# A change to a kernel

A Trainium2 kernel in raw Bass. Each change is traced through the code before it is run; then its result is given, and at the end why.

## The inputs

From the reference program:

~~~python
D_MODEL = 1024
BATCH = 1
SEQ = 256
DEPTH = 2
D_MIX = D_MODEL
SSM_WIDTH = D_MIX // 2
SSM_CH = 16
SSM_GROUPS = SSM_WIDTH // SSM_CH
SSM_STATE = 64
GM_WIDTH = D_MIX - SSM_WIDTH
GM_HEADS = 4
GM_HEAD_DIM = GM_WIDTH // GM_HEADS
GM_CHUNK = 128
D_FF = ((8 * D_MODEL // 3 + 127) // 128) * 128
IN_COLS = SSM_WIDTH + 2 * GM_WIDTH
EPS = 1e-6
DT_MIN = 1e-3
DT_MAX = 1e-1
kernel_name = "hybrid_s5_gmlp_macaron"
_drawn_inputs = setup_inputs
def setup_inputs(seed: int = 0) -> dict:
    key = jax.random.key(seed)
    ks = jax.random.split(key, 26)
    f32 = jnp.float32
    nrm = lambda k, shape, scale: scale * jax.random.normal(k, shape, f32)
    gain = lambda k, shape: 1.0 + 0.05 * jax.random.normal(k, shape, f32)
    n_idx = jnp.arange(SSM_STATE, dtype=f32)
    return {
        "x": jax.random.normal(ks[0], (BATCH, SEQ, D_MODEL), f32),
        "norm_ffn1": gain(ks[1], (DEPTH, D_MODEL)),
        "ffn1_w_in": nrm(ks[2], (DEPTH, D_MODEL, 2 * D_FF), D_MODEL ** -0.5),
        "ffn1_w_out": nrm(ks[3], (DEPTH, D_FF, D_MODEL), D_FF ** -0.5),
        "norm_mix": gain(ks[4], (DEPTH, D_MODEL)),
        "mix_w_in": nrm(ks[5], (DEPTH, D_MODEL, IN_COLS), D_MODEL ** -0.5),
        "ssm_a_re": -0.5 + nrm(ks[6], (DEPTH, SSM_GROUPS, SSM_STATE), 0.01),
        "ssm_a_im": math.pi * n_idx + nrm(ks[7], (DEPTH, SSM_GROUPS, SSM_STATE), 0.01),
        "ssm_log_dt": jax.random.uniform(ks[8], (DEPTH, SSM_GROUPS), f32,
                                         math.log(DT_MIN), math.log(DT_MAX)),
        "ssm_b_re": nrm(ks[9], (DEPTH, SSM_GROUPS, SSM_STATE, SSM_CH), (2 * SSM_CH) ** -0.5),
        "ssm_b_im": nrm(ks[10], (DEPTH, SSM_GROUPS, SSM_STATE, SSM_CH), (2 * SSM_CH) ** -0.5),
        "ssm_c_re": nrm(ks[11], (DEPTH, SSM_GROUPS, SSM_CH, SSM_STATE), (2 * SSM_STATE) ** -0.5),
        "ssm_c_im": nrm(ks[12], (DEPTH, SSM_GROUPS, SSM_CH, SSM_STATE), (2 * SSM_STATE) ** -0.5),
        "ssm_d": nrm(ks[13], (DEPTH, SSM_GROUPS, SSM_CH), 1.0),
        "ssm_glu_w": nrm(ks[14], (DEPTH, SSM_GROUPS, SSM_CH, 2 * SSM_CH), SSM_CH ** -0.5),
        "ssm_glu_b": nrm(ks[15], (DEPTH, SSM_GROUPS, 2 * SSM_CH), 0.02),
        "gm_v_gain": gain(ks[16], (DEPTH, GM_WIDTH)),
        "gm_w_s": nrm(ks[17], (DEPTH, GM_HEADS, GM_CHUNK, GM_CHUNK), 0.5 * GM_CHUNK ** -0.5),
        "gm_b_s": 1.0 + nrm(ks[18], (DEPTH, GM_HEADS, GM_CHUNK), 0.1),
        "gain_ssm_out": gain(ks[19], (DEPTH, SSM_WIDTH)),
        "gain_gm_out": gain(ks[20], (DEPTH, GM_WIDTH)),
        "mix_w_out": nrm(ks[21], (DEPTH, D_MIX, D_MODEL), D_MIX ** -0.5),
        "norm_ffn2": gain(ks[22], (DEPTH, D_MODEL)),
        "ffn2_w_in": nrm(ks[23], (DEPTH, D_MODEL, 2 * D_FF), D_MODEL ** -0.5),
        "ffn2_w_out": nrm(ks[24], (DEPTH, D_FF, D_MODEL), D_FF ** -0.5),
        "norm_final": gain(ks[25], (D_MODEL,)),
    }
def setup_inputs(seed=0):
    import zlib
    import numpy as np
    out = dict(_drawn_inputs(seed))
    spreads = {}
    factors = {'ssm_a_re': 200.0,
     'ssm_glu_b': 2.83,
     'gm_v_gain': 5.142,
     'norm_ffn2': 2.919,
     'ssm_a_im': 26.688,
     'ssm_log_dt': 26.976,
     'ssm_b_re': 35.792,
     'ssm_b_im': 36.144,
     'ssm_c_re': 36.472,
     'ssm_c_im': 36.96}
    for name, (base, spread) in spreads.items():
        noise = np.random.default_rng([zlib.crc32(name.encode()), seed]).standard_normal(out[name].shape)
        drawn = base * np.exp(spread * noise) if base else spread * noise
        out[name] = __import__('jax').numpy.asarray(drawn.astype(out[name].dtype))
    for name, factor in factors.items():
        out[name] = (out[name] * factor).astype(out[name].dtype)
    return out
~~~

## The kernel

This version passes the check below. Parts that the changes do not touch are left out, as marked.

~~~python
import math
from contextlib import ExitStack
import numpy as np
import concourse.bass as bass
from concourse import mybir
F32 = mybir.dt.float32
F32R = mybir.dt.float32r
I32 = mybir.dt.int32
ALU = mybir.AluOpType
ACT = mybir.ActivationFunctionType
AXX = mybir.AxisListType.X
DEPTH, L, D, P = 2, 256, 1024, 128
FF = 2816
KT = D // P
FT = FF // P
NB = KT // 2
G, CH, ST = 32, 16, 64
NQ = G // 2
T = 4
NC = L // T
HEADS = 4
EPS = 1e-6
RAW, RING = 3, 3
FFN_CH = FT + FT // 2
MIX0 = FFN_CH
FFN2 = MIX0 + 10
CHUNKS = FFN2 + FFN_CH
HALVES = 2 * CHUNKS
# ... lines 29 to 34 stand in the diff
    return l * HALVES + h + 1 + RING
def slot_free_count(l, h):
    first = {0: 2, 1: 3, 2: 1}
    return l * HALVES + (first[h] if h in first else h - RING + 1 + RING)
def raw_free_count(l, c):
    first = {0: 6, 1: 2, 2: 4}
    return l * HALVES + (first[c] if c in first else 2 * c + 2)
def build(nc, a, out):
    stack = ExitStack()
    with stack:
        def sb(name, shape, dt=F32):
            return stack.enter_context(nc.sbuf_tensor(name, shape, dt))
        def sem(name):
            return stack.enter_context(nc.semaphore(name))
# ... lines 49 to 51 left out
        gw = sb("gw", [P, NQ, 2, P])
        u_blk = sb("u_blk", [P, NQ, 2, 32])
        t1 = sb("t1", [P, NQ, NC])
        t2 = sb("t2", [P, NQ, NC])
        t3 = sb("t3", [P, NQ, NC])
        ug = sb("ug", [P, 2, 512])
        vg = sb("vg", [P, 2, 512])
        vn = sb("vn", [P, 2, 512])
# ... lines 60 to 64 left out
        h_re = sb("h_re", [P, NQ, NC + 1])
        h_im = sb("h_im", [P, NQ, NC + 1])
        pad = sb("pad", [P, (10240 - 8 * NQ * (NC + 1)) // 4])
        raw = sb("raw", [P, RAW, 2048])
        w_hi = sb("w_hi", [P, RING, 1024], F32R)
        w_lo = sb("w_lo", [P, RING, 1024], F32R)
        x = sb("x", [P, KT, L])
        x_hi = sb("x_hi", [P, KT, L], F32R)
        x_lo = sb("x_lo", [P, KT, L], F32R)
# ... lines 74 to 76 left out
        cosn = sb("cosn", [P, NQ, NC])
        sinn = sb("sinn", [P, NQ, NC])
        decay = sb("decay", [P, NQ, NC])
        gw_c = sb("gw_c", [32, NQ, 2, 32])
        ws_raw = sb("ws_raw", [P, HEADS, P])
        ws_p = sb("ws_p", [P, HEADS, P])
        ws_t = ws_raw
        vgain = sb("vgain", [P, 512])
        vg_row = sb("vg_row", [1, 512])
        ident = sb("ident", [P, P])
# ... lines 87 to 94 stand in the diff
        hid = up_s
        xs2 = sb("xs2", [P, 3, L])
# ... lines 97 to 118 left out
        vms = sb("vms", [P, 8])
        vrs = sb("vrs", [P, 8])
# ... lines 121 to 123 left out
        bank = [stack.enter_context(nc.psum_tensor(f"bank{i}", [P, 512], F32)) for i in range(4)]
        acc = stack.enter_context(nc.psum_tensor("acc", [P, NB, 512], F32))
# ... lines 126 to 129 left out
        x_full, gain_full = sem("x_full"), sem("gain_full")
        stored = sem("stored")
        hi_done, lo_done, half_done = sem("hi_done"), sem("lo_done"), sem("half_done")
        gu_read, gate_done, silu_done = sem("gu_read"), sem("gate_done"), sem("silu_done")
        hid_done, hhi_done, hlo_done = sem("hid_done"), sem("hhi_done"), sem("hlo_done")
        acc_done, x_done = sem("acc_done"), sem("x_done")
        xhi_done, xlo_done = sem("xhi_done"), sem("xlo_done")
        sqa_done, diag_done, row_done, rb_done = sem("sqa_done"), sem("diag_done"), sem("row_done"), sem("rb_done")
        sq_done, ssq_done, ms_done, rstd_done = sem("sq_done"), sem("ssq_done"), sem("ms_done"), sem("rstd_done")
        const_done, zero_done, gain_t, gain_done = sem("const_done"), sem("zero_done"), sem("gain_t"), sem("gain_done")
        gain_cp = sem("gain_cp")
        pool_chain = sem("pool_chain")
        pe_held, pool_held, sp_held, act_held = sem("pe_held"), sem("pool_held"), sem("sp_held"), sem("act_held")
        small_done, w1_done, prep_mm, prep_ev = sem("small_done"), sem("w1_done"), sem("prep_mm"), sem("prep_ev")
        msb_done, ktw_done, tables_done, gw_done = sem("msb_done"), sem("ktw_done"), sem("tables_done"), sem("gw_done")
        ku_done = sem("ku_done")
        zs_done, u_done, e_done, rot_done, turn_done = sem("zs_done"), sem("u_done"), sem("e_done"), sem("rot_done"), sem("turn_done")
        scan_done, un_done, state_done = sem("scan_done"), sem("un_done"), sem("state_done")
        v_done, vsq_done, vss_done, vms_done, vrs_done, vn_done = (
            sem("v_done"), sem("vsq_done"), sem("vss_done"), sem("vms_done"), sem("vrs_done"), sem("vn_done"))
        ug_done, s_done, gm_done = sem("ug_done"), sem("s_done"), sem("gm_done")
        y_done, yg_done, z_done, zb_done, tanh_done, o_done, yt_done = (
            sem("y_done"), sem("yg_done"), sem("z_done"), sem("zb_done"), sem("tanh_done"), sem("o_done"), sem("yt_done"))
        oss_done, oms_done, ors_done, on_done, yT_done = (
            sem("oss_done"), sem("oms_done"), sem("ors_done"), sem("on_done"), sem("yT_done"))
# ... lines 155 to 160 stand in the diff
        def x_fin(k):
            return (t1, t2)[k // 4][:].rearrange("p q n -> p (q n)")[:, (k % 4) * L:(k % 4) * L + L]
        def spread(ap, n):
            return ap.unsqueeze(2).broadcast_to([ap.shape[0], ap.shape[1], n])
        block = stack.enter_context(nc.Block())
        @block.sync
        def _(sp):
# ... lines 168 to 181 left out
            def load_down(l, c, it, w_out, k2):
                src = w_out[l, bass.ds(k2 * 2 * P, 2 * P), :].rearrange("(t p) m -> p t m", p=P)
                load(l, c, it, src, lambda r: r.rearrange("p (t m) -> p t m", t=2))
            def load_ffn(l, c0, w_in, w_out):
# ... lines 186 to 195 left out
                with sp.Fori(0, 3) as it:
                    for k in range(3):
                        load_down(l, c0 + FT + 2 + k, it, w_out, it * 3 + 2 + k)
# ... lines 199 to 205 stand in the diff
                small(sraw[:, 2:34], a["ssm_d"][l].rearrange("(q g) c -> q (g c)", g=2))
# ... lines 207 to 241 left out
            sp.wait_ge(stored, 2 * T * 16)
        @block.tensor
        def _(pe):
            mm = nc.tensor.matmul
            def split_ready(l, h, it=0):
                pe.wait_ge(lo_done, l * HALVES + h + 1 + 6 + it * 6)
            def three(o, hi_a, lo_a, hi_b, lo_b, first, last):
# ... lines 249 to 268 stand in the diff
                for m in range(KT):
                    w = slice(m * P, m * P + P)
# ... lines 271 to 315 left out
            def prep_group(l, it, g):
# ... lines 317 to 324 left out
                for q in range(4):
                    for r in range(2):
                        ins = mm(bank[2][:, q * 32:(q + 1) * 32],
                                 w1[:, r, q].rearrange("p s g c -> p (s g c)"),
                                 cw[:, r, bass.ds(n * 4 + q, 1), 0, :, :].rearrange("p q g c -> p (q g c)"),
                                 start=r == 0, stop=r == 1)
# ... lines 331 to 338 stand in the diff
                    prep_small(l)
                up_chunk(l, c0 + 3, 0, ffn_i, 3)
# ... lines 341 to 367 left out
            def in_half(l, k, half, banks):
# ... lines 369 to 371 left out
                for k2 in range(2):
                    kt = (k % 2) * 4 + half * 2 + k2
                    if k < 2:
                        pe.wait_ge(xlo_done, l * 32 + 8 + kt + 1)
                    w = slice(k2 * 512, k2 * 512 + 512)
                    for hh in range(2):
                        t = slice(hh * P, hh * P + P)
                        last = three(bank[banks[hh]][:, :], x_hi[:, kt, t], x_lo[:, kt, t],
                                     w_hi[:, s, w], w_lo[:, s, w], kt == 0, kt == KT - 1)
                last.then_inc(half_done, 1)
# ... lines 382 to 388 stand in the diff
                    for h in range(2):
# ... lines 390 to 392 left out
                if b < NB - 1:
# ... lines 394 to 402 stand in the diff
                in_chunk(l, 0, (0, 1))
# ... lines 404 to 415 left out
                in_half(l, 2, 1, (2, 3))
# ... lines 417 to 422 stand in the diff
                for q in range(NQ):
                    o = bank[q // 8][:, (q % 8) * NC:(q % 8 + 1) * NC]
# ... lines 425 to 428 left out
                    ins = mm(o, cw[:, 1, q, 1:T + 1].rearrange("p j g c -> p (j g c)"), h_im[:, q, 0:NC],
# ... lines 430 to 440 stand in the diff
                            for h in range(2):
# ... lines 442 to 473 stand in the diff
            norm_sum(DEPTH * 12 + 4)
            pe.wait_ge(fin_x, KT)
            for h in range(2):
                for k in range(KT):
                    src = x_fin(k)[:, h * P:h * P + P]
# ... lines 479 to 481 left out
        def _(act):
            A = nc.scalar.activation
            def split_half(l, h, it=0):
                c = h // 2
                s = c % RAW
                if h % 2 == 0:
                    act.wait_ge(raw_full[s], (l * RAW_USES[s] + c // RAW + 1 + it) * 32)
                act.wait_ge(half_done, slot_free_count(l, h) + it * 6)
                A(w_hi[:, h % RING, :], raw[:, s, (h % 2) * 1024:(h % 2) * 1024 + 1024],
                  ACT.Copy).then_inc(hi_done, 1)
            def split(l, c, it=0):
                split_half(l, 2 * c, it)
                split_half(l, 2 * c + 1, it)
# ... lines 495 to 510 left out
            def hidden(l, ffn_i, f, it=None):
                n = l * 2 * FT + ffn_i * FT + f + 1 + (0 if it is None else it * 3)
                act.wait_ge(gate_done, n)
                A(gate_s[:, :], gate_s[:, :], ACT.Silu).then_inc(silu_done, 1)
                act.wait_ge(hid_done, n)
                if it is None:
                    dst = h_hi[:, f, :]
                else:
                    dst = h_hi[:, bass.ds(it * 3 + f, 1), :].rearrange("p a c -> p (a c)")
                A(dst, hid[:, :], ACT.Copy).then_inc(hhi_done, 1)
# ... lines 521 to 523 left out
            def prep_group(l, it, g):
# ... lines 525 to 527 left out
                act.sem_inc(act_held, 1)
                for k in range(2):
# ... lines 530 to 545 stand in the diff
                    A(cd[:, 0, 0].rearrange("p q c -> p (q c)"), bank[3][:, 0:256], ACT.Copy)
                    A(cd[:, 0, 1].rearrange("p q c -> p (q c)"), bank[3][:, 256:512], ACT.Copy,
# ... lines 548 to 567 stand in the diff
                        prep_group(l, it, 0)
# ... lines 569 to 571 left out
                        prep_group(l, it, 1)
# ... lines 573 to 592 stand in the diff
                norm_in(l, 1, MIX0 + 1)
                split(l, MIX0 + 2)
                act.wait_ge(rstd_done, l * 3 + 2)
                act.wait_ge(half_done, half_count(l, 2 * MIX0 + 3))
                for h in range(2):
                    A(zs(h), bank[h][:, :], ACT.Copy, scale=rstd_c[:, h:h + 1]).then_inc(zs_done, 1)
# ... lines 599 to 607 left out
                act.wait_ge(half_done, half_count(l, 2 * MIX0 + 11))
                for h in range(2):
                    A(ug[:, h, :], bank[h][:, :], ACT.Gelu_apprx_tanh, scale=rstd_c[:, h:h + 1]).then_inc(ug_done, 1)
                def row_sums(src, n):
# ... lines 612 to 628 stand in the diff
                split(l, MIX0 + 8)
                split(l, MIX0 + 9)
# ... lines 631 to 633 left out
            for b in range(NB):
                act.wait_ge(x_done, DEPTH * 12 + b + 1)
                if b > 1:
                    act.wait_ge(sq_done, DEPTH * 12 + b - 1)
                A(xsq[b % 2][:, :], x[:, 2 * b:2 * b + 2, :].rearrange("p k c -> p (k c)"),
                  ACT.Square).then_inc(sqa_done, 1)
# ... lines 640 to 652 stand in the diff
                    ALU.mult, ALU.subtract).then_inc(xlo_done, 1)
            def residual(l, b, accs, last_half, scale):
                if b < NB - 1:
                    dve.wait_ge(acc_done, l * ACCS + accs + b + 1)
                else:
                    dve.wait_ge(half_done, half_count(l, last_half))
# ... lines 659 to 674 left out
            def hidden(l, ffn_i, c0, f, it=None):
                step = 0 if it is None else it
                n = l * 2 * FT + ffn_i * FT + f + 1 + step * 3
                dve.wait_ge(half_done, half_count(l, 2 * (c0 + f) + 1) + step * 6)
                if f == 0:
                    dve.wait_ge(rb_done, l * 2 + ffn_i + 1)
                o = bank[f % 3]
                TT(gate_s[:, :], o[:, 0:L], rstd[:, :], ALU.mult).then_inc(gate_done, 1)
                dve.wait_ge(hlo_done, n)
                TT(up_s[:, :], o[:, L:2 * L], rstd[:, :], ALU.mult).then_inc(gu_read, 1)
                dve.wait_ge(silu_done, n)
                dve.wait_ge(gu_read, n + 3)
                TT(hid[:, :], gate_s[:, :], up_s[:, :], ALU.mult).then_inc(hid_done, 1)
                dve.wait_ge(hhi_done, n)
                if it is None:
                    hi, lo = h_hi[:, f, :], h_lo[:, f, :]
                else:
                    r = bass.ds(it * 3 + f, 1)
                    hi, lo = (t[:, r, :].rearrange("p a c -> p (a c)") for t in (h_hi, h_lo))
                TT(lo, hid[:, :], hi.bitcast(F32), ALU.subtract).then_inc(hlo_done, 1)
            def ffn(l, ffn_i, c0):
# ... lines 696 to 712 stand in the diff
                for k in range(2):
                    split(l, c0 + 30 + k)
                if ffn_i == 0:
                    dve.wait_ge(msb_done, l + 1)
# ... lines 717 to 722 left out
            dve.sem_inc(lo_done, 6)
            dve.sem_inc(hlo_done, 1)
            dve.sem_inc(gu_read, 3)
            nc.vector.memset(x[:, :, :], 0.0).then_inc(zero_done, 1)
# ... lines 727 to 734 stand in the diff
                split(l, MIX0)
                residual_norm(l, 1, ACC_FFN, 2 * MIX0 - 1, 0.5)
# ... lines 737 to 745 left out
                dve.wait_ge(tables_done, l + 1)
                dve.wait_ge(ku_done, l + 1)
                TT(t1[:, :, :], e_re, cosn[:, :, :], ALU.mult).then_inc(rot_done, 1)
# ... lines 749 to 755 stand in the diff
                                             0.0, ALU.mult, ALU.add).then_inc(scan_done, 1)
                dve.wait_ge(turn_done, l * 2 + 2)
# ... lines 758 to 776 stand in the diff
                    for i in range(HEADS):
# ... lines 778 to 783 stand in the diff
                for i in range(HEADS):
                    w = slice(i * P, i * P + P)
                    STT(vg[:, :, w], bank[2 + i // 2][:, (i % 2) * L:(i % 2) * L + L].rearrange("p (h d) -> p h d", h=2),
                        sv[:, 96 + i:97 + i], ug[:, :, w], ALU.add, ALU.mult).then_inc(gm_done, 1)
# ... lines 788 to 794 left out
                def out_split(first, n):
                    for i in range(4):
                        k = first + i
                        src = turned[n][i // 2][:, (i % 2) * L:(i % 2) * L + L]
                        g = gain[:, 24 + k:25 + k]
                        dve.wait_ge(yT_done, l * 4 + 2 * n + i // 2 + 1)
                        TS(x_hi[:, k, :], src, g, None, ALU.mult).then_inc(yh_done, 1)
# ... lines 802 to 815 stand in the diff
                    q = slice(8 * hf, 8 * hf + 8)
                    STT(t3[:, q, :], t2[:, q, :], 1.0, t3[:, q, :], ALU.add, ALU.mult).then_inc(o_done, 1)
                dve.wait_ge(o_done, l * 2 + 2)
# ... lines 819 to 828 stand in the diff
                ffn(l, 1, FFN2)
            for b in range(NB):
# ... lines 831 to 837 stand in the diff
            for h in range(2):
# ... lines 839 to 843 left out
        def _(pool):
            steps = [0]
            def link(ins):
                steps[0] += 1
                ins.then_inc(pool_chain, 1)
                pool.wait_ge(pool_chain, steps[0])
# ... lines 850 to 857 left out
            def copy(o, i):
                link(nc.gpsimd.tensor_copy(o, i))
            def inv_sqrt(o, m, done):
                n = neg_half[:, 0:1]
                ins = nc.gpsimd.tensor_tensor(o, m, n.broadcast_to([P, m.shape[1]]), ALU.pow)
                ins.then_inc(done, 1)
            def squares(l, n):
                for b in range(NB):
                    pool.wait_ge(sqa_done, l * 12 + 4 * n + b + 1)
                    lo, hi = xsq[b % 2][:, 0:L], xsq[b % 2][:, L:2 * L]
                    if b == 0:
                        ins = nc.gpsimd.tensor_tensor(xs2[:, 0, :], lo, hi, ALU.add)
                    else:
                        tt(xs2[:, 1, :], lo, hi, ALU.add)
                        ins = nc.gpsimd.tensor_tensor(xs2[:, 0, :], xs2[:, 0, :], xs2[:, 1, :], ALU.add)
# ... lines 873 to 882 left out
            def S(i, n=1):
                return sc[:, i:i + n, :].rearrange("p i q -> p (i q)")
# ... lines 885 to 890 left out
            def exp(o, arg):
# ... lines 892 to 899 left out
                horner(p, r, [1 / 5040, 1 / 720, 1 / 120, 1 / 24, 1 / 6, 0.5, 1.0, 1.0])
# ... lines 901 to 914 stand in the diff
            for t in (w1, cw, kt_w):
                v = t[:].rearrange(("p a b c d e -> p (a b c d e)" if len(t.shape) == 6 else "p a b c -> p (a b c)"))
                link(nc.gpsimd.memset(v, 0.0))
            restart()
            with pool.Fori(0, DEPTH) as l:
# ... lines 920 to 998 left out
                for i in range(T + 1):
# ... lines 1000 to 1002 left out
                    for g2 in range(2):
                        rows = slice(ST * g2, ST * g2 + ST)
# ... lines 1005 to 1013 left out
                cmul4 = [four(cr), four(ci)]
# ... lines 1015 to 1027 stand in the diff
                        n *= 2
                        if n < NC:
# ... lines 1030 to 1037 stand in the diff
                        pool.sem_inc(pool_held, 1)
                    for g2 in range(2):
                        rows = slice(ST * g2, ST * g2 + ST)
                        dst = w1[rows, :, :, :, g2, :].rearrange("p r q s c -> p (r q s) c")
                        ins = nc.gpsimd.tensor_copy(dst, bp[rows, i].rearrange("p r q s c -> p (r q s) c"))
                        if g2:
                            ins.then_inc(w1_done, 1)
                            pool.wait_ge(w1_done, l * 4 + i + 1)
                            pool.sem_inc(pool_held, 1)
# ... lines 1047 to 1053 stand in the diff
                   spread(sv[96:128, 48:64], 32), ALU.mult)
# ... lines 1055 to 1083 stand in the diff
                squares(l, 2)
                pool.wait_ge(ms_done, l * 3 + 3)
# ... lines 1086 to 1088 left out
            pool.wait_ge(ms_done, DEPTH * 3 + 1)
# ... lines 1090 to 1103 left out
~~~

## The check

Each version is built for the chip and then run in the instruction-level simulator with its race detector on. The run must end, and the outputs must be finite and agree with the reference within bounds. A version can fail by a data race, a semaphore race, a deadlock, NaN or inf, wrong values, a read of memory that it has not written, or a refusal by the build. The simulator fills memory that was never written with NaN and refuses most reads of bytes that still belong to an earlier tile.

## Change 1, to the kernel above

~~~diff
--- before.py
+++ after.py
@@ -29,6 +29,9 @@
 RAW_USES = [len([c for c in range(CHUNKS) if c % RAW == s]) for s in range(RAW)]
 ACCS = 3 * (2 * FT + 8)
 ACC_FFN, ACC_MIX = 3 * FT, 3 * FT + 3 * 8
+GAIN_FIN = 3 * KT * DEPTH
+GAIN_OUT = GAIN_FIN + KT
+GAINS = GAIN_OUT + 2 * 4 * DEPTH
 PREP = 8
 LOADS = 22
 def half_count(l, h):
@@ -87,8 +90,8 @@
         ones = sb("ones", [P, P])
         neg_half = sb("neg_half", [P, 1])
         neg_one = sb("neg_one", [P, 1])
-        gain_rows = ws_p[0:DEPTH * 32 + 8, 0, :]
-        gains = sb("gains", [P, DEPTH * 32 + 8])
+        gain_rows = ws_p[0:GAINS, 0, :]
+        gains = sb("gains", [P, GAINS])
         gain = sb("gain", [P, 32])
         gate_s = sb("gate_s", [P, L])
         up_s = sb("up_s", [P, L])
@@ -155,6 +158,7 @@
         fin_x, fin_t, fin_y = sem("fin_x"), sem("fin_t"), sem("fin_y")
         yh_done = sem("yh_done")
         turned = ((acc[:, 0, :], acc[:, 1, :]), (bank[2][:, :], bank[3][:, :]))
+        z_bank = ((bank[2], bank[3]), (bank[0], bank[1]))
         fin_banks = ((bank[0][:, :], bank[1][:, :]), (acc[:, 0, :], acc[:, 1, :]))
         def zs(h):
             return (t1, t2)[h][:].rearrange("p q n -> p (q n)")[:, 0:512]
@@ -199,7 +203,7 @@
             def small(dst, src):
                 sp.dma_start(dst, src).then_inc(small_full, 16)
             def load_small(l):
-                sp.wait_ge(const_done, 1)
+                sp.wait_ge(const_done, 2)
                 small(spk[:, 0, :], a["ssm_a_re"][l].rearrange("(q g) p -> q (g p)", g=2))
                 small(spk[:, 1, :], a["ssm_a_im"][l].rearrange("(q g) p -> q (g p)", g=2))
                 small(sraw[:, 0:2], a["ssm_log_dt"][l].rearrange("(q g) -> q g", g=2))
@@ -249,20 +253,23 @@
                 mm(o, hi_a, hi_b, start=first, stop=False)
                 mm(o, hi_a, lo_b, start=False, stop=False)
                 return mm(o, lo_a, hi_b, start=False, stop=last)
+            def up_half(l, c, it, ffn_i, f, half):
+                if half == 0:
+                    pe.wait_ge(gu_read, l * 2 * FT + ffn_i * FT + max(f + 1, 3) + it * 3)
+                o = bank[f % 3]
+                h = 2 * c + half
+                s = h % RING
+                split_ready(l, h, it)
+                for k in range(KT):
+                    if c in (0, FFN2) and half == 0:
+                        pe.wait_ge(xlo_done, l * 32 + (24 if c else 0) + k + 1)
+                    w = slice(k * P, k * P + P)
+                    last = three(o[:, half * L:half * L + L], w_hi[:, s, w], w_lo[:, s, w],
+                                 x_hi[:, k, :], x_lo[:, k, :], k == 0, k == KT - 1)
+                last.then_inc(half_done, 1)
             def up_chunk(l, c, it, ffn_i, f):
-                pe.wait_ge(gu_read, l * 2 * FT + ffn_i * FT + max(f + 1, 3) + it * 3)
-                o = bank[f % 3]
                 for half in range(2):
-                    h = 2 * c + half
-                    s = h % RING
-                    split_ready(l, h, it)
-                    for k in range(KT):
-                        if c in (0, FFN2) and half == 0:
-                            pe.wait_ge(xlo_done, l * 32 + (24 if c else 0) + k + 1)
-                        w = slice(k * P, k * P + P)
-                        last = three(o[:, half * L:half * L + L], w_hi[:, s, w], w_lo[:, s, w],
-                                     x_hi[:, k, :], x_lo[:, k, :], k == 0, k == KT - 1)
-                    last.then_inc(half_done, 1)
+                    up_half(l, c, it, ffn_i, f, half)
             def down_half(l, h, it, hi_b, lo_b, first, last):
                 s = h % RING
                 split_ready(l, h, it)
@@ -331,8 +338,9 @@
                 ins.then_inc(prep_mm, 1)
             def ffn(l, ffn_i, c0):
                 up_chunk(l, c0, 0, ffn_i, 0)
+                up_half(l, c0 + 1, 0, ffn_i, 1, 0)
                 norm_sum(l * 12 + 8 * ffn_i + 4)
-                up_chunk(l, c0 + 1, 0, ffn_i, 1)
+                up_half(l, c0 + 1, 0, ffn_i, 1, 1)
                 norm_row(l, ffn_i)
                 up_chunk(l, c0 + 2, 0, ffn_i, 2)
                 if ffn_i == 0:
@@ -382,7 +390,9 @@
             def in_chunk(l, k, banks):
                 for half in range(2):
                     in_half(l, k, half, banks)
-            pe.wait_ge(const_done, 2)
+            pe.wait_ge(const_done, 1)
+            pe.wait_ge(gain_full, 16 * 6)
+            nc.tensor.transpose(bank[3][:, 0:GAINS], gain_rows[:, :], ident[0:GAINS, 0:GAINS]).then_inc(gain_t, 1)
             pe.wait_ge(x_full, 16 * 2 * T)
             for b in range(NB):
                 for k in range(2):
@@ -394,9 +404,7 @@
                     ins.then_inc(acc_done, 1)
                 else:
                     ins.then_inc(half_done, RING)
-            pe.wait_ge(gain_full, 16 * (5 * DEPTH + 1))
-            nr = DEPTH * 32 + 8
-            nc.tensor.transpose(bank[3][:, 0:nr], gain_rows[:, :], ident[0:nr, 0:nr]).then_inc(gain_t, 1)
+            pe.wait_ge(const_done, 2)
             pe.wait_ge(gain_done, 1)
             with pe.Fori(0, DEPTH) as l:
                 ffn(l, 0, 0)
@@ -417,6 +425,11 @@
                 in_chunk(l, 3, (2, 3))
                 in_chunk(l, 4, (0, 1))
                 in_chunk(l, 5, (0, 1))
+                pe.wait_ge(vn_done, l * 8 + 8)
+                for i in range(HEADS):
+                    ins = mm(bank[2 + i // 2][:, (i % 2) * L:(i % 2) * L + L], ws_t[:, i, :],
+                             vn[:, :, i * P:(i + 1) * P], start=True, stop=True)
+                ins.then_inc(s_done, 1)
                 pe.wait_ge(ug_done, l * 2 + 2)
                 pe.wait_ge(state_done, l * 2 + 2)
                 pe.wait_ge(ktw_done, l * 10 + 10)
@@ -430,11 +443,6 @@
                              start=False, stop=True)
                     if q % 8 == 7:
                         ins.then_inc(y_done, 1)
-                pe.wait_ge(vn_done, l * 8 + 8)
-                for i in range(HEADS):
-                    ins = mm(bank[2 + i // 2][:, (i % 2) * L:(i % 2) * L + L], ws_t[:, i, :],
-                             vn[:, :, i * P:(i + 1) * P], start=True, stop=True)
-                ins.then_inc(s_done, 1)
                 def turn(src, o):
                     for b in range(2):
                         for i in (2 * b, 2 * b + 1):
@@ -442,32 +450,29 @@
                                 c = (i % 2) * L + h * P
                                 ins = nc.tensor.transpose(o[b][:, c:c + P], src[:, h, i * P:(i + 1) * P], ident[:, :])
                         ins.then_inc(yT_done, 1)
-                pe.wait_ge(gw_done, l + 1)
-                for hf in range(2):
-                    if hf == 0:
-                        pe.wait_ge(yg_done, l * 2 + 2)
-                    else:
-                        pe.wait_ge(gm_done, l * 4 + 4)
-                    for f in range(2):
-                        for q in range(8):
-                            ins = mm(bank[2 * hf + f][:, q * NC:(q + 1) * NC], gw[:, 8 * hf + q, f, :],
-                                     t1[:, 8 * hf + q, :], start=True, stop=True)
-                    ins.then_inc(z_done, 1)
                 pe.wait_ge(on_done, l * 4 + 2)
                 pe.sem_inc(pe_held, 1)
                 turn(vg, turned[0])
+                pe.wait_ge(gw_done, l + 1)
+                pe.wait_ge(gm_done, l * 4 + 4)
+                for hf in range(2):
+                    pe.wait_ge(yg_done, l * 2 + hf + 1)
+                    for f in range(2):
+                        for q in range(8):
+                            ins = mm(z_bank[hf][f][:, q * NC:(q + 1) * NC], gw[:, 8 * hf + q, f, :],
+                                     t1[:, 8 * hf + q, :], start=True, stop=True)
+                    ins.then_inc(z_done, 1)
                 def out_chunk(k, first, last):
                     for half in range(2):
                         kt = (4 + 2 * k + half) % KT
+                        pe.wait_ge(xlo_done, l * 32 + 16 + (2 * k + half + 1 if k else 4))
                         down_half(l, 2 * (MIX0 + 6 + k) + half, 0, x_hi[:, kt, :], x_lo[:, kt, :],
                                   first and half == 0, last and half == 1)
-                pe.wait_ge(xlo_done, l * 32 + 20)
                 out_chunk(0, True, False)
                 out_chunk(1, False, False)
                 pe.wait_ge(on_done, l * 4 + 4)
                 pe.sem_inc(pe_held, 1)
                 turn(ug, turned[1])
-                pe.wait_ge(xlo_done, l * 32 + 24)
                 out_chunk(2, False, False)
                 out_chunk(3, False, True)
                 ffn(l, 1, FFN2)
@@ -530,16 +535,17 @@
                     A(eb[:, q, k, :], bank[k][:, :].rearrange("p (q m) -> p q m", q=4), ACT.Copy)
                 A(m_sb[:, q, :], bank[2][:, 0:P].rearrange("p (q m) -> p q m", q=4), ACT.Copy).then_inc(prep_ev, 1)
             def ffn(l, ffn_i, c0):
+                split(l, c0 + 2)
                 act.wait_ge(row_done, l * 2 + ffn_i + 1)
                 A(rstd[:, :], bank[3][:, 0:L], ACT.Copy).then_inc(rb_done, 1)
                 hidden(l, ffn_i, 0)
-                split(l, c0 + 2)
+                split(l, c0 + 3)
                 hidden(l, ffn_i, 1)
-                split(l, c0 + 3)
+                split(l, c0 + 4)
                 hidden(l, ffn_i, 2)
                 if ffn_i == 0:
                     evac(l, 0, sv[:, :], bank[3][:, 0:100])
-                split(l, c0 + 4)
+                split(l, c0 + 5)
                 hidden(l, ffn_i, 3)
                 if ffn_i == 0:
                     act.wait_ge(prep_mm, l * PREP + 2)
@@ -548,20 +554,21 @@
                       scale=-1.0).then_inc(prep_ev, 1)
                 with act.Fori(0, 5) as it:
                     for k in range(3):
-                        split(l, c0 + 5 + k, it)
+                        split(l, c0 + 6 + k, it)
                         hidden(l, ffn_i, 4 + k, it)
                 for f in (19, 20):
-                    split(l, c0 + f + 1)
+                    split(l, c0 + f + 2)
                     hidden(l, ffn_i, f)
-                split(l, c0 + 22)
-                hidden(l, ffn_i, 21)
+                split_half(l, 2 * c0 + 46)
                 if ffn_i == 0:
                     evac(l, 2, ws_t[:].rearrange("p i (j n) -> p i j n", j=T),
                          bank[3][:, :].rearrange("p (i n j) -> p i j n", i=HEADS, j=T))
-                split(l, c0 + 23)
+                split_half(l, 2 * c0 + 47)
+                hidden(l, ffn_i, 21)
+                split_half(l, 2 * c0 + 48)
                 if ffn_i == 0:
                     evac(l, 3, vgain[:, :], bank[3][:, :])
-                split(l, c0 + 24)
+                split_half(l, 2 * c0 + 49)
                 with act.Fori(0, 2) as it:
                     split(l, c0 + 25, it)
                     if ffn_i == 0:
@@ -573,20 +580,20 @@
                     split_half(l, 2 * c0 + 55, it)
                 split(l, c0 + 31)
                 split(l, c0 + 32)
-            for l in range(DEPTH):
-                for i, name in enumerate(("norm_ffn1", "norm_mix", "norm_ffn2")):
-                    act.dma_start(gain_rows[l * 32 + i * 8:l * 32 + i * 8 + 8, :],
-                                 a[name][l].rearrange("(t p) -> t p", p=P)).then_inc(gain_full, 16)
-                for i, name in enumerate(("gain_ssm_out", "gain_gm_out")):
-                    act.dma_start(gain_rows[l * 32 + 24 + i * 4:l * 32 + 28 + i * 4, :],
-                                 a[name][l].rearrange("(t p) -> t p", p=P)).then_inc(gain_full, 16)
-            act.dma_start(gain_rows[DEPTH * 32:DEPTH * 32 + 8, :],
-                         a["norm_final"].rearrange("(t p) -> t p", p=P)).then_inc(gain_full, 16)
+            for i, name in enumerate(("norm_ffn1", "norm_mix", "norm_ffn2", "norm_final")):
+                src = a[name] if name == "norm_final" else a[name].rearrange("l d -> (l d)")
+                n = src.shape[0] // P
+                act.dma_start(gain_rows[i * KT * DEPTH:i * KT * DEPTH + n, :],
+                              src.rearrange("(t p) -> t p", p=P)).then_inc(gain_full, 16)
+            for i, name in enumerate(("gain_ssm_out", "gain_gm_out")):
+                first = GAIN_OUT + i * 4 * DEPTH
+                act.dma_start(gain_rows[first:first + 4 * DEPTH, :],
+                              a[name].rearrange("l (t p) -> (l t) p", p=P)).then_inc(gain_full, 16)
             act.wait_ge(gain_t, 1)
-            A(gains[:, :], bank[3][:, 0:DEPTH * 32 + 8], ACT.Copy).then_inc(gain_done, 1)
+            A(gains[:, :], bank[3][:, 0:GAINS], ACT.Copy).then_inc(gain_done, 1)
             with act.Fori(0, DEPTH) as l:
                 split(l, 0)
-                act.wait_ge(gain_cp, l + 1)
+                act.wait_ge(gain_cp, l * 2 + 2)
                 norm_in(l, 0, 1)
                 ffn(l, 0, 0)
                 split(l, MIX0)
@@ -612,17 +619,18 @@
                     for h in range(2):
                         A(xsq[h][:, :], src[:, h, :], ACT.Square,
                           accum_out=oss[:, 2 * n + h:2 * n + h + 1]).then_inc(oss_done, 1)
+                split_half(l, 2 * MIX0 + 14)
+                act.wait_ge(gm_done, l * 4 + 4)
+                row_sums(vg, 0)
                 for hf in range(2):
                     act.wait_ge(y_done, l * 2 + hf + 1)
                     A(t1[:, 8 * hf:8 * hf + 8, :].rearrange("p q n -> p (q n)"), bank[hf][:, :],
                       ACT.Gelu_apprx_tanh).then_inc(yg_done, 1)
-                act.wait_ge(gm_done, l * 4 + 4)
-                row_sums(vg, 0)
                 for hf in range(2):
                     act.wait_ge(zb_done, l * 4 + 2 * hf + 1)
                     A(t2[:, 8 * hf:8 * hf + 8, :], t2[:, 8 * hf:8 * hf + 8, :], ACT.Tanh,
                       scale=0.5).then_inc(tanh_done, 1)
-                split(l, MIX0 + 7)
+                split_half(l, 2 * MIX0 + 15)
                 act.wait_ge(yt_done, l * 2 + 2)
                 act.wait_ge(oss_done, l * 4 + 2)
                 row_sums(ug, 1)
@@ -640,13 +648,14 @@
         @block.vector
         def _(dve):
             TT, TS, STT = nc.vector.tensor_tensor, nc.vector.tensor_scalar, nc.vector.scalar_tensor_tensor
+            def split_half(l, h, it=0):
+                s = h // 2 % RAW
+                dve.wait_ge(hi_done, l * HALVES + h + 1 + it * 6)
+                TT(w_lo[:, h % RING, :], raw[:, s, (h % 2) * 1024:(h % 2) * 1024 + 1024],
+                   w_hi[:, h % RING, :].bitcast(F32), ALU.subtract).then_inc(lo_done, 1)
             def split(l, c, it=0):
-                s = c % RAW
-                for half in range(2):
-                    h = 2 * c + half
-                    dve.wait_ge(hi_done, l * HALVES + h + 1 + it * 6)
-                    TT(w_lo[:, h % RING, :], raw[:, s, half * 1024:half * 1024 + 1024],
-                       w_hi[:, h % RING, :].bitcast(F32), ALU.subtract).then_inc(lo_done, 1)
+                split_half(l, 2 * c, it)
+                split_half(l, 2 * c + 1, it)
             def norm_lo(l, n, k):
                 dve.wait_ge(xhi_done, l * 24 + n * 8 + k + 1)
                 STT(x_lo[:, k, :], x[:, k, :], gain[:, n * 8 + k:n * 8 + k + 1], x_hi[:, k, :].bitcast(F32),
@@ -696,17 +705,15 @@
                 split(l, c0 + 1)
                 mean(l, 2 * ffn_i)
                 norm_diag(l, ffn_i)
-                hidden(l, ffn_i, c0, 0)
-                for f in (1, 2):
-                    split(l, c0 + 1 + f)
+                for f in range(3):
+                    split(l, c0 + 2 + f)
                     hidden(l, ffn_i, c0, f)
                 with dve.Fori(0, 6) as it:
                     for k in range(3):
-                        split(l, c0 + 4 + k, it)
+                        split(l, c0 + 5 + k, it)
                         hidden(l, ffn_i, c0, 3 + k, it)
-                split(l, c0 + 22)
+                split(l, c0 + 23)
                 hidden(l, ffn_i, c0, 21)
-                split(l, c0 + 23)
                 with dve.Fori(0, 2) as it:
                     for k in range(3):
                         split(l, c0 + 24 + k, it)
@@ -727,8 +734,12 @@
             dve.wait_ge(zero_done, 1)
             with dve.Fori(0, DEPTH) as l:
                 dve.wait_ge(gain_done, 1)
-                nc.vector.tensor_copy(gain[:, :], gains[:, bass.ds(l * 32, 32)]).then_inc(gain_cp, 1)
-                dve.wait_ge(gain_cp, l + 1)
+                for first, kinds, n, src in ((0, 3, KT, 0), (3 * KT, 2, 4, GAIN_OUT)):
+                    nc.vector.tensor_copy(
+                        gain[:, first:first + kinds * n].rearrange("p (i l t) -> p i l t", i=kinds, l=1),
+                        gains[:, src:src + kinds * n * DEPTH].rearrange("p (i l t) -> p i l t", i=kinds, l=DEPTH)[
+                            :, :, bass.ds(l, 1), :]).then_inc(gain_cp, 1)
+                dve.wait_ge(gain_cp, l * 2 + 2)
                 split(l, 0)
                 residual_norm(l, 0, 0, -1, 0.5)
                 ffn(l, 0, 0)
@@ -749,7 +760,7 @@
                 TT(t3[:, :, :], e_im, sinn[:, :, :], ALU.mult).then_inc(rot_done, 1)
                 TT(t2[:, :, :], e_im, cosn[:, :, :], ALU.mult).then_inc(rot_done, 1)
                 TT(h_re[:, :, 1:NC + 1], e_re, sinn[:, :, :], ALU.mult).then_inc(rot_done, 1)
-                split(l, MIX0 + 4)
+                split_half(l, 2 * MIX0 + 8)
                 flat = "p q n -> p (q n)"
                 dve.wait_ge(turn_done, l * 2 + 1)
                 nc.vector.tensor_tensor_scan(t3[:].rearrange(flat), decay[:].rearrange(flat), t1[:].rearrange(flat),
@@ -758,19 +769,20 @@
                 dve.wait_ge(scan_done, l * 2 + 1)
                 nc.vector.tensor_tensor_scan(t1[:].rearrange(flat), decay[:].rearrange(flat), t2[:].rearrange(flat),
                                              0.0, ALU.mult, ALU.add).then_inc(scan_done, 1)
-                split(l, MIX0 + 5)
+                split_half(l, 2 * MIX0 + 9)
+                dve.wait_ge(scan_done, l * 2 + 2)
+                TT(h_re[:, :, 1:NC + 1], t3[:, :, :], cosn[:, :, :], ALU.mult).then_inc(un_done, 1)
+                TT(t2[:, :, :], t1[:, :, :], sinn[:, :, :], ALU.mult).then_inc(un_done, 1)
+                split_half(l, 2 * MIX0 + 10)
+                TT(h_im[:, :, 1:NC + 1], t3[:, :, :], sinn[:, :, :], ALU.mult).then_inc(un_done, 1)
+                dve.wait_ge(un_done, l * 4 + 3)
+                TT(t3[:, :, :], t1[:, :, :], cosn[:, :, :], ALU.mult).then_inc(un_done, 1)
                 dve.wait_ge(vsq_done, l + 1)
                 nc.vector.tensor_reduce(vss[:, :], vn[:].rearrange("p h (i d) -> p (h i) d", d=P), AXX,
                                         ALU.add).then_inc(vss_done, 1)
                 dve.wait_ge(vss_done, l + 1)
                 TS(vms[:, :], vss[:, :], 1.0 / P, EPS, ALU.mult, ALU.add).then_inc(vms_done, 1)
-                dve.wait_ge(scan_done, l * 2 + 2)
-                TT(h_re[:, :, 1:NC + 1], t3[:, :, :], cosn[:, :, :], ALU.mult).then_inc(un_done, 1)
-                TT(t2[:, :, :], t1[:, :, :], sinn[:, :, :], ALU.mult).then_inc(un_done, 1)
-                TT(h_im[:, :, 1:NC + 1], t3[:, :, :], sinn[:, :, :], ALU.mult).then_inc(un_done, 1)
-                dve.wait_ge(un_done, l * 4 + 3)
-                TT(t3[:, :, :], t1[:, :, :], cosn[:, :, :], ALU.mult).then_inc(un_done, 1)
-                split(l, MIX0 + 6)
+                split_half(l, 2 * MIX0 + 11)
                 dve.wait_ge(vrs_done, l + 1)
                 dve.wait_ge(prep_ev, l * PREP + PREP)
                 for h in range(2):
@@ -778,6 +790,7 @@
                         w = slice(i * P, i * P + P)
                         STT(vn[:, h, w], vg[:, h, w], vrs[:, h * HEADS + i:h * HEADS + i + 1], vgain[:, w],
                             ALU.mult, ALU.mult).then_inc(vn_done, 1)
+                split(l, MIX0 + 6)
                 dve.wait_ge(s_done, l + 1)
                 dve.wait_ge(ug_done, l * 2 + 2)
                 dve.wait_ge(vn_done, l * 8 + 8)
@@ -802,14 +815,15 @@
                         dve.wait_ge(yh_done, l * 8 + 4 * n + i + 1)
                         STT(x_lo[:, k, :], src, g, x_hi[:, k, :].bitcast(F32), ALU.mult,
                             ALU.subtract).then_inc(xlo_done, 1)
+                split_half(l, 2 * MIX0 + 14)
                 out_norm(vg, 0)
+                out_split(4, 0)
                 for hf in range(2):
                     dve.wait_ge(z_done, l * 2 + hf + 1)
                     q = slice(8 * hf, 8 * hf + 8)
-                    v = [bank[2 * hf + f][:, :].rearrange("p (q n) -> p q n", n=NC) for f in range(2)]
+                    v = [z_bank[hf][f][:, :].rearrange("p (q n) -> p q n", n=NC) for f in range(2)]
                     TT(t2[:, q, :], v[1], spread(sv[:, 80 + 8 * hf:88 + 8 * hf], NC), ALU.add).then_inc(zb_done, 1)
                     STT(t3[:, q, :], v[0], 0.5, spread(b1h[:, q], NC), ALU.mult, ALU.add).then_inc(zb_done, 1)
-                out_split(4, 0)
                 for hf in range(2):
                     dve.wait_ge(tanh_done, l * 2 + hf + 1)
                     dve.wait_ge(zb_done, l * 4 + 2 * hf + 2)
@@ -819,10 +833,10 @@
                 for h in range(2):
                     nc.vector.transpose(ug[:, h, :].rearrange("p (q c) -> p q c", c=32),
                                         t3[:, :, 32 * h:32 * h + 32]).then_inc(yt_done, 1)
-                split(l, MIX0 + 7)
-                split(l, MIX0 + 8)
+                split_half(l, 2 * MIX0 + 15)
                 out_norm(ug, 1)
                 out_split(0, 1)
+                split(l, MIX0 + 8)
                 split(l, MIX0 + 9)
                 split(l, FFN2)
                 residual_norm(l, 2, ACC_MIX, 2 * FFN2 - 1, 1.0)
@@ -831,7 +845,7 @@
                 residual(DEPTH, b, 0, -1, 0.5)
             dve.wait_ge(x_done, DEPTH * 12 + NB)
             for k in range(KT):
-                TS(x_fin(k), x[:, k, :], gains[:, DEPTH * 32 + k:DEPTH * 32 + k + 1], None, ALU.mult).then_inc(fin_x, 1)
+                TS(x_fin(k), x[:, k, :], gains[:, GAIN_FIN + k:GAIN_FIN + k + 1], None, ALU.mult).then_inc(fin_x, 1)
             dve.wait_ge(ssq_done, 3 * DEPTH + 1)
             TS(ms_c[:, :], bank[3][:, 0:2], 1.0 / D, EPS, ALU.mult, ALU.add).then_inc(ms_done, 1)
             dve.wait_ge(rstd_done, 3 * DEPTH + 1)
@@ -901,14 +915,14 @@
                 ts(k, k, -127.0, 128.0, ALU.max, ALU.min)
                 ts(ki[:, 0:NQ], k, 127.0, 8388608.0, ALU.add, ALU.mult)
                 tt(o, p, ki[:, 0:NQ].bitcast(F32), ALU.mult)
-            link(nc.gpsimd.memset(gw_c[:, :, :, :], 0.0))
-            pool.sem_inc(const_done, 1)
             link(nc.gpsimd.memset(ident[:, :], 0.0))
             link(nc.gpsimd.affine_select(out=ident[:, :], in_=ident[:, :], compare_op=ALU.not_equal, fill=1.0,
                                          base=0, pattern=[[-1, P]], channel_multiplier=1))
             link(nc.gpsimd.memset(two_ident, 0.0))
             link(nc.gpsimd.affine_select(out=two_ident, in_=two_ident, compare_op=ALU.not_equal, fill=2.0,
                                          base=0, pattern=[[-1, P]], channel_multiplier=1))
+            pool.sem_inc(const_done, 1)
+            link(nc.gpsimd.memset(gw_c[:, :, :, :], 0.0))
             link(nc.gpsimd.memset(neg_half[:, :], -0.5))
             link(nc.gpsimd.memset(neg_one[:, :], -1.0))
             nc.gpsimd.memset(ones[:, :], 1.0).then_inc(const_done, 1)
@@ -1015,13 +1029,13 @@
                 cmul(bps(0, 3), bps(1, 3), cmul4[0], cmul4[1], b4[0], b4[1], u4, v4)
                 for s in (2, 1, 0):
                     cmul(bps(0, s), bps(1, s), four(lr), four(li), bps(0, s + 1), bps(1, s + 1), u4, v4)
-                def make_tables():
-                    link(nc.gpsimd.memset(cosn[:, :, 0:1], 1.0))
-                    link(nc.gpsimd.memset(sinn[:, :, 0:1], 0.0))
-                    copy(S(0), S(24))
-                    copy(S(1), S(26))
-                    n = 1
-                    while n < NC:
+                def make_tables(n, last):
+                    if n == 1:
+                        link(nc.gpsimd.memset(cosn[:, :, 0:1], 1.0))
+                        link(nc.gpsimd.memset(sinn[:, :, 0:1], 0.0))
+                        copy(S(0), S(24))
+                        copy(S(1), S(26))
+                    while n < last:
                         big = [t_[:, 0:NQ * n].rearrange("p (q n) -> p q n", n=n) for t_ in (pt1, pt2)]
                         cmul(cosn[:, :, n:2 * n], sinn[:, :, n:2 * n], spread(S(0), n), spread(S(1), n),
                              cosn[:, :, 0:n], sinn[:, :, 0:n], big[0], big[1])
@@ -1030,8 +1044,9 @@
                             cmul(S(2), S(3), S(0), S(1), S(0), S(1), S(5), S(6))
                             copy(S(0), S(2))
                             copy(S(1), S(3))
-                    copy(decay[:, :, :], spread(S(29), NC))
-                    nc.gpsimd.memset(decay[:, :, 0:1], 0.0).then_inc(tables_done, 1)
+                    if n == NC:
+                        copy(decay[:, :, :], spread(S(29), NC))
+                        nc.gpsimd.memset(decay[:, :, 0:1], 0.0).then_inc(tables_done, 1)
                 for i in range(4):
                     if i:
                         pool.wait_ge(prep_mm, l * PREP + 4 + i)
@@ -1047,7 +1062,9 @@
                         else:
                             link(ins)
                     if i == 0:
-                        make_tables()
+                        make_tables(1, 16)
+                    elif i == 1:
+                        make_tables(16, 32)
                 pool.wait_ge(prep_ev, l * PREP + PREP)
                 dg = pt1[96:128, :].rearrange("p (q c) -> p q c", c=32)
                 tt(dg, ident[96:128, 96:128].unsqueeze(1).broadcast_to([32, NQ, 32]),
@@ -1055,29 +1072,32 @@
                 nc.gpsimd.tensor_tensor(m_sb[96:128, :, :], m_sb[96:128, :, :], dg, ALU.add).then_inc(msb_done, 1)
                 pool.wait_ge(msb_done, l + 1)
                 pool.sem_inc(pool_held, 1)
+                make_tables(32, NC)
                 squares(l, 1)
                 pool.wait_ge(ms_done, l * 3 + 2)
                 inv_sqrt(rstd_c[:, :], ms_c[:, :], rstd_done)
-                link(nc.gpsimd.memset(gw[:].rearrange("p q f m -> p (q f m)"), 0.0))
-                for j in range(T):
-                    rows = slice(32 * j, 32 * j + 32)
-                    copy(gw[rows, :, :, rows].rearrange("p q f m -> p (q f) m"),
-                         gw_c[:].rearrange("p q f m -> p (q f) m"))
-                pool.sem_inc(gw_done, 1)
                 link(nc.gpsimd.memset(h_re[:, :, 0:1], 0.0))
                 nc.gpsimd.memset(h_im[:, :, 0:1], 0.0).then_inc(ku_done, 1)
+                link(nc.gpsimd.memset(gw[:].rearrange("p q f m -> p (q f m)"), 0.0))
                 pool.wait_ge(rot_done, l * 4 + 2)
                 nc.gpsimd.tensor_tensor(t1[:, :, :], t1[:, :, :], t3[:, :, :], ALU.add).then_inc(turn_done, 1)
                 pool.wait_ge(rot_done, l * 4 + 4)
                 nc.gpsimd.tensor_tensor(t2[:, :, :], t2[:, :, :], h_re[:, :, 1:NC + 1], ALU.subtract).then_inc(turn_done, 1)
-                pool.wait_ge(vms_done, l + 1)
-                inv_sqrt(vrs[:, :], vms[:, :], vrs_done)
                 pool.wait_ge(un_done, l * 4 + 2)
                 nc.gpsimd.tensor_tensor(h_re[:, :, 1:NC + 1], h_re[:, :, 1:NC + 1], t2[:, :, :],
                                         ALU.subtract).then_inc(state_done, 1)
                 pool.wait_ge(un_done, l * 4 + 4)
                 nc.gpsimd.tensor_tensor(h_im[:, :, 1:NC + 1], h_im[:, :, 1:NC + 1], t3[:, :, :],
                                         ALU.add).then_inc(state_done, 1)
+                pool.wait_ge(vms_done, l + 1)
+                inv_sqrt(vrs[:, :], vms[:, :], vrs_done)
+                pool.wait_ge(state_done, l * 2 + 2)
+                pool.sem_inc(pool_held, 1)
+                for j in range(T):
+                    rows = slice(32 * j, 32 * j + 32)
+                    copy(gw[rows, :, :, rows].rearrange("p q f m -> p (q f) m"),
+                         gw_c[:].rearrange("p q f m -> p (q f) m"))
+                pool.sem_inc(gw_done, 1)
                 for i in range(2):
                     pool.wait_ge(oms_done, l * 2 + i + 1)
                     inv_sqrt(ors[:, 2 * i:2 * i + 2], oms[:, 2 * i:2 * i + 2], ors_done)
~~~

### Trace

1. Hunks in order.
 - Constants: GAIN_FIN, GAIN_OUT, GAINS; `gain_rows` and `gains` now use GAINS for the same size.
 - `z_bank` is added. `load_small` waits `const_done` 2.
 - PE: `up_half` is split out of `up_chunk`; in `ffn`, `norm_sum` moves between the two halves of chunk c0+1. The gain transpose moves ahead of the x transposes.
 - PE mixer: the s matmuls (banks 2, 3) move before y (banks 0, 1); `turn(vg)` moves before z; z uses `z_bank`; `xlo_done` waits are finer.
 - Act: splits lead by one more chunk, the FFN tail is in halves, there are 6 gain DMAs, and `row_sums(vg, 0)` comes before the y Gelu.
 - DVE: matching split order, two gain copies, un before vss, `out_split(4, 0)` before z.
 - Pool: constants are reordered, `make_tables` runs in three parts, the gw copies move after state.

2. Gains. GAIN_FIN = 3*8*2 = 48, GAIN_OUT = 56, GAINS = 72, the old width. Rows: the norms at 0, 16, 32 (16 each), final 48..55, outs 56..63 and 64..71. Six DMAs give 96, which `16 * 6` waits for. The copy for layer l takes i*16 + l*8 into gain column i*8, and 56 + i*8 + l*4 into 24 + i*4. `GAIN_FIN + k` is 48..55. Increments of `gain_cp` are two per layer, and both waits use l*2+2. The indexing is right.

3. Is `ident` ready for the earlier transpose? Its memset and select are linked before `pool.sem_inc(const_done, 1)`, as is `two_ident`. `gw_c` is cleared after that, but `load_small` now waits for 2, signalled by the `ones` memset after the linked clear. PE takes const_done 2 and gain_done before the loop. Closed.

4. FFN start, layer 0. For h >= 3 the slot count is h+1, meaning half h-3 is done on top of the initial 3. Act `split(c0+2)` is h = 4, 5 and needs halves 1 and 2. Half 2 is `up_half(..., 1, 0)`, now ahead of `norm_sum`; its low part comes from DVE `split(c0+1)` before `mean`. So Act can reach `row_done` without a cycle. DVE splits c0+2 before hidden 0, and Act has produced it before `rb_done`.

5. Steady state. Act does `split(c0+f+2)` then hidden f; it needs half 0 of chunk f+1. PE there waits gu_read f+2, which is the up read of f-2 (count f'+4). The low part of chunk f+1 is split by DVE before hidden f-1, already served by Act. At f = 5: chunk 7, half 12, gu_read 7, from f' = 3. No cycle. Act loop chunks are 6..20 with hidden 4..18, then 21, 22 with 19, 20. DVE loop chunks are 5..22 with hidden 3..20. Six halves a trip keep ring slots, and three chunks keep raw slots.

6. Prep at the start: does `split(c0+4)`, now before `evac(l, 0, ...)`, wait for something behind that evacuation? It needs half 6, after `prep_small(l)` on PE. The body of `prep_small` is left out; were it to wait for prep_ev within itself, Act would block. Nothing printed shows such a wait.

7. FFN tail. Act: half 46 needs half 43 (f = 21, low part split at hidden 19). Half 47 needs half 44, the first down half, and now precedes hidden 21; DVE likewise splits c0+23 before hidden 21. If PE required hlo_done of f = 21 before half 44, this would hang. Chunk c0+22 covers hidden rows 0 and 1, so the data does not need it, but the PE wait is in lines left out. Order of increments agrees on both engines: 44..49 in sequence. Half 48 needs 45, and 49 needs 46. Open only for unseen lines.

8. Mixer DVE. Order is half 8, scan, 9, un1 and un2, 10, un3, un4, vss, vms, 11, vn, 12, 13. hi 11 needs half 8, hi 12 half 9, hi 13 half 10; each low part is already done whichever way Act places vsq. Pool waits un 4 before vms, and DVE issues un 4 before vms. `un_done` 3 still guards the t3 overwrite.

9. s before y. Banks 2 and 3 held v. `vn_done` 8 stands behind `vrs_done`, then `vms`, `vss_done` and `vsq_done`; the Act reads before vsq are in the omitted lines, but vn itself consumes vg. `ws_t` is covered by DVE's prep_ev wait ahead of vn. gm then waits s_done, ug_done and vn_done.

10. z. `z_bank[0]` is banks 2, 3, last read by gm; PE waits gm_done l*4+4. `z_bank[1]` is banks 0, 1, read by the y Gelu; hf = 1 waits yg_done l*2+2, both reads. hf = 0 reads t1[0:8] after yg_done 1. The Trainium skill makes two engines on one PSUM bank and quadrant a collision; here each pair is separated. Writers of t2 and t3 come after z, hence after state_done.

11. Is there a cycle in the output part? Act: half 14 (needs 11), gm, row_sums(vg), Gelu, tanh, half 15 (needs 12), row_sums(ug). DVE: 14, out_norm(vg), out_split(4,0), zb, yt, 15, out_norm(ug), out_split(0,1), split 8. PE: y, turn(vg), z, out_chunk 0 (halves 12, 13), 1 (14, 15), turn(ug). Half 12 waits xlo 20, so acc banks 0 and 1 have been read before `start` there. Half 15 precedes on_done 4. Chunk 1 waits 19, 20; chunk 2 waits 21, 22 for kt 0, 1; chunk 3 waits 23, 24. Every wait has an earlier supplier.

12. Pool. `make_tables(1,16)`, `(16,32)`, `(32,NC)` carry S(0), S(1) across; squaring runs at n = 16 and 32, and the printed preparation between does not touch them. `big` at n = 32 is 512 columns, the width `dg` uses. dg is waited by msb_done before the last part. DVE waits tables_done and ku_done. The gw copies follow the linked memset, and PE waits gw_done before z.

13. The riskiest new access is z writing banks 0 and 1; `pe.wait_ge(yg_done, l * 2 + hf + 1)` closes it. The remaining doubt is a hang from an unseen PE wait at half 44 or in `prep_small`. The printed lines show no fault, so the forecast is a pass.

Verdict before the run: it passes the check (chance of passing: 70 in 100).

### Result

The version passed the check.

## Why change 1 passed

A near version failed with a data race:

~~~text
PsumBankConflict: PSUM bank conflict (core 0): PE WRITE(acc) and the earlier DVE READ(acc) both use PSUM bank 4, partitions 0-31, and nothing orders them: the earlier instruction is DVE instruction #243 and engine PE is only synchronized with DVE instructions through #241.
[cut]
~~~

From that version to this one:

~~~diff
--- before.py
+++ after.py
@@ -466,5 +466,5 @@
                     for half in range(2):
                         kt = (4 + 2 * k + half) % KT
-                        pe.wait_ge(xlo_done, l * 32 + 16 + 2 * k + half + 1)
+                        pe.wait_ge(xlo_done, l * 32 + 16 + (2 * k + half + 1 if k else 4))
                         down_half(l, 2 * (MIX0 + 6 + k) + half, 0, x_hi[:, kt, :], x_lo[:, kt, :],
                                   first and half == 0, last and half == 1)
@@ -1073,6 +1073,4 @@
                 pool.wait_ge(msb_done, l + 1)
                 pool.sem_inc(pool_held, 1)
-                pool.wait_ge(msb_done, l + 1)
-                pool.sem_inc(pool_held, 1)
                 make_tables(32, NC)
                 squares(l, 1)
~~~

The place where the near version broke is the first output projection. `turn(vg, turned[0])` leaves its transposes in `acc[:, 0, :]` and `acc[:, 1, :]`. DVE reads each of the four blocks twice in `out_split(4, 0)`, and `xlo_done` rises only after the second read. The four blocks raise it to l*32 + 17 through 20. PE then writes the projection into `acc`, starting with half 0 of chunk 0.

By data alone, 17 is enough for that half, because it needs only kt 4. The bank needs more. Blocks i = 0 and 1 share `acc[:, 0, :]`, and blocks 2 and 3 share `acc[:, 1, :]`. The line `16 + (2 * k + half + 1 if k else 4)` makes chunk 0 wait for 20, when all eight reads are done.

The near version waited for `l * 32 + 16 + 2 * k + half + 1`, which is l*32 + 17 for half 0 of chunk 0. Its message says PE was synchronized with DVE only through #241, so that nothing ordered #243, a read of bank 4, before the write. Likely #241 is block 0's `STT` and #243 one of block 1's two reads.

The deciding rule, one bank and quadrant for one engine at a time, is in the message and in the Trainium skill's PSUM page. The pass settles nothing about a chip.

The trace in hindsight. The forecast was right. Step 11 decided it: "Half 12 waits xlo 20, so acc banks 0 and 1 have been read before `start` there" is exactly what the near version lacked. Recounted, the `xlo_done` targets 19 and 20, 21 and 22, 23 and 24 for chunks 1 to 3 hold. 

Step 13 ranked z into banks 0 and 1 as riskiest, while the near run broke at `acc`. Steps 6 and 7 left open a PE wait in `prep_small` and one ahead of half 44, both in left-out lines; the result shows that neither hangs in this run. Step 9 also leaned on left-out Act reads before `vsq_done`.

To carry over. When one wait ahead of a group of matmuls is split into finer waits per operand, check the destination PSUM banks as well as the operands: the first write into a bank and quadrant must wait for every other engine's earlier read of that bank and quadrant, not just for the block the matmul consumes.
